# A change to a kernel

A Trainium2 kernel in Tile. Each change is traced through the code before it is run; then its result is given, and at the end why.

## The reference

~~~python
import jax, jax.numpy as jnp
from jax import lax
import numpy as np
D_MODEL = 1024
BATCH = 1
SEQ = 1024
DEPTH = 2
CHUNK = 64
N_MIXERS = 2
FOX_HEADS = 8
FOX_HEAD_DIM = D_MODEL // FOX_HEADS
Q_BLOCK = 128
RET_HEADS = 4
RET_QK_DIM = D_MODEL // RET_HEADS
RET_V_DIM = 2 * D_MODEL // RET_HEADS
D_FF = -(-8 * D_MODEL // (3 * 256)) * 256
ROPE_BASE = 10000.0
EPS = 1e-6
N_FOX_LAYERS = (DEPTH + 1) // 2
N_RET_LAYERS = DEPTH // 2
kernel_name = "fox_retnet_interleaved_trunk"
def rmsnorm(x, g):
    xf = x.astype(jnp.float32)
    y = xf * lax.rsqrt(jnp.mean(xf * xf, axis=-1, keepdims=True) + EPS)
    return (y * g.astype(jnp.float32)).astype(x.dtype)
def forgetting_attention(h, w_in, b_f, w_out):
    B, S, _ = h.shape
    H, dh = FOX_HEADS, FOX_HEAD_DIM
    proj = h @ w_in
    q = proj[..., :D_MODEL].reshape(B, S, H, dh).transpose(0, 2, 1, 3)
    k = proj[..., D_MODEL:2 * D_MODEL].reshape(B, S, H, dh).transpose(0, 2, 1, 3)
    v = proj[..., 2 * D_MODEL:3 * D_MODEL].reshape(B, S, H, dh).transpose(0, 2, 1, 3)
    log_f = jax.nn.log_sigmoid((proj[..., 3 * D_MODEL:] + b_f).astype(jnp.float32))
    c = jnp.cumsum(log_f, axis=1).transpose(0, 2, 1)
    nb = S // Q_BLOCK
    qb = q.reshape(B, H, nb, Q_BLOCK, dh).transpose(2, 0, 1, 3, 4)
    cb = c.reshape(B, H, nb, Q_BLOCK).transpose(2, 0, 1, 3)
    pos = jnp.arange(S)
    qpos = pos.reshape(nb, Q_BLOCK)
    scale = dh ** -0.5
    def block(args):
        qi, ci, pi = args
        s = jnp.einsum('bhqd,bhkd->bhqk', qi, k).astype(jnp.float32) * scale
        s = s + (ci[..., :, None] - c[:, :, None, :])
        s = jnp.where(pi[:, None] >= pos[None, :], s, -jnp.inf)
        p = jax.nn.softmax(s, axis=-1).astype(v.dtype)
        return jnp.einsum('bhqk,bhkd->bhqd', p, v)
    o = lax.map(block, (qb, cb, qpos))
    o = o.transpose(1, 0, 3, 2, 4).reshape(B, S, H * dh)
    return o @ w_out
def rotate(t, cos, sin):
    half = t.shape[-1] // 2
    t1, t2 = t[..., :half], t[..., half:]
    return jnp.concatenate([t1 * cos - t2 * sin, t1 * sin + t2 * cos], axis=-1)
def retention(h, w_in, w_out):
    B, S, _ = h.shape
    H, dk, dv, C = RET_HEADS, RET_QK_DIM, RET_V_DIM, CHUNK
    N = S // C
    proj = h @ w_in
    q = proj[..., :D_MODEL].reshape(B, S, H, dk)
    k = proj[..., D_MODEL:2 * D_MODEL].reshape(B, S, H, dk)
    v = proj[..., 2 * D_MODEL:4 * D_MODEL].reshape(B, S, H, dv)
    g = proj[..., 4 * D_MODEL:]
    half = dk // 2
    inv = ROPE_BASE ** (-jnp.arange(half, dtype=jnp.float32) / half)
    ang = jnp.arange(S, dtype=jnp.float32)[:, None] * inv[None, :]
    cos, sin = jnp.cos(ang)[:, None, :], jnp.sin(ang)[:, None, :]
    q = rotate(q.astype(jnp.float32), cos, sin)
    k = rotate(k.astype(jnp.float32), cos, sin) * (dk ** -0.5)
    v = v.astype(jnp.float32)
    log_gamma = jnp.log(jnp.asarray(1.0 - 2.0 ** (-5.0 - np.arange(H)), dtype=jnp.float32))
    idx = jnp.arange(C, dtype=jnp.float32)
    d_intra = jnp.exp(log_gamma[:, None, None] * jnp.abs(idx[:, None] - idx[None, :]))
    q_decay = jnp.exp(log_gamma[:, None] * (idx[None, :] + 1.0))
    k_decay = jnp.exp(log_gamma[:, None] * (C - 1.0 - idx[None, :]))
    chunk_decay = jnp.exp(log_gamma * C)
    to_chunks = lambda t: t.reshape(B, N, C, H, t.shape[-1]).transpose(1, 0, 3, 2, 4)
    qc, kc, vc = to_chunks(q), to_chunks(k), to_chunks(v)
    def step(state, inp):
        qi, ki, vi = inp
        a = jnp.einsum('bhid,bhjd->bhij', qi, ki) * d_intra
        inner = jnp.einsum('bhij,bhjv->bhiv', a, vi)
        cross = jnp.einsum('bhid,bhdv->bhiv', qi, state) * q_decay[None, :, :, None]
        new_state = state * chunk_decay[None, :, None, None] + jnp.einsum(
            'bhjd,bhjv->bhdv', ki * k_decay[None, :, :, None], vi)
        return new_state, inner + cross
    state0 = jnp.zeros((B, H, dk, dv), jnp.float32)
    _, y = lax.scan(step, state0, (qc, kc, vc))
    y = y.transpose(1, 0, 3, 2, 4).reshape(B, S, H, dv)
    mu = jnp.mean(y, axis=-1, keepdims=True)
    var = jnp.mean(jnp.square(y - mu), axis=-1, keepdims=True)
    y = ((y - mu) * lax.rsqrt(var + EPS)).reshape(B, S, H * dv).astype(h.dtype)
    return (jax.nn.silu(g) * y) @ w_out
def swiglu(h, w_in, w_out):
    gu = h @ w_in
    return (jax.nn.silu(gu[..., :D_FF]) * gu[..., D_FF:]) @ w_out
def setup_inputs(seed: int = 0) -> dict:
    key = jax.random.key(seed)
    ks = jax.random.split(key, 12)
    f32 = jnp.float32
    x = jax.random.normal(ks[0], (BATCH, SEQ, D_MODEL), f32)
    norm_mix = 1.0 + 0.02 * jax.random.normal(ks[1], (DEPTH, D_MODEL), f32)
    norm_ffn = 1.0 + 0.02 * jax.random.normal(ks[2], (DEPTH, D_MODEL), f32)
    fox_w_in = jax.random.normal(ks[3], (N_FOX_LAYERS, D_MODEL, 3 * D_MODEL + FOX_HEADS), f32) * D_MODEL ** -0.5
    fox_b_f = 3.0 + 0.5 * jax.random.normal(ks[4], (N_FOX_LAYERS, FOX_HEADS), f32)
    fox_w_out = jax.random.normal(ks[5], (N_FOX_LAYERS, D_MODEL, D_MODEL), f32) * D_MODEL ** -0.5
    ret_w_in = jax.random.normal(ks[6], (N_RET_LAYERS, D_MODEL, 6 * D_MODEL), f32) * D_MODEL ** -0.5
    ret_w_out = jax.random.normal(ks[7], (N_RET_LAYERS, 2 * D_MODEL, D_MODEL), f32) * (2 * D_MODEL) ** -0.5
    ffn_w_in = jax.random.normal(ks[8], (DEPTH, D_MODEL, 2 * D_FF), f32) * D_MODEL ** -0.5
    ffn_w_out = jax.random.normal(ks[9], (DEPTH, D_FF, D_MODEL), f32) * D_FF ** -0.5
    final_norm = 1.0 + 0.02 * jax.random.normal(ks[10], (D_MODEL,), f32)
    return {"x": x, "norm_mix": norm_mix, "norm_ffn": norm_ffn,
            "fox_w_in": fox_w_in, "fox_b_f": fox_b_f, "fox_w_out": fox_w_out,
            "ret_w_in": ret_w_in, "ret_w_out": ret_w_out,
            "ffn_w_in": ffn_w_in, "ffn_w_out": ffn_w_out, "final_norm": final_norm}
def reference(x, norm_mix, norm_ffn, fox_w_in, fox_b_f, fox_w_out, ret_w_in, ret_w_out,
              ffn_w_in, ffn_w_out, final_norm):
    for i in range(DEPTH):
        h = rmsnorm(x, norm_mix[i])
        j = i // N_MIXERS
        if i % N_MIXERS == 0:
            x = x + forgetting_attention(h, fox_w_in[j], fox_b_f[j], fox_w_out[j])
        else:
            x = x + retention(h, ret_w_in[j], ret_w_out[j])
        h = rmsnorm(x, norm_ffn[i])
        x = x + swiglu(h, ffn_w_in[i], ffn_w_out[i])
    return rmsnorm(x, final_norm)
_drawn_inputs = setup_inputs
def setup_inputs(seed=0):
    import zlib
    import numpy as np
    out = dict(_drawn_inputs(seed))
    spreads = {}
    factors = {}
    for name, (base, spread) in spreads.items():
        noise = np.random.default_rng([zlib.crc32(name.encode()), seed]).standard_normal(out[name].shape)
        drawn = base * np.exp(spread * noise) if base else spread * noise
        out[name] = __import__('jax').numpy.asarray(drawn.astype(out[name].dtype))
    for name, factor in factors.items():
        out[name] = (out[name] * factor).astype(out[name].dtype)
    return out
~~~

## The kernel

This version passes the check below. Parts that the changes do not touch are left out, as marked.

~~~python
from contextlib import ExitStack
import numpy as np
import concourse.bass as bass
import concourse.bass_isa as bass_isa
import concourse.tile as tile
from concourse import mybir
from concourse._compat import with_exitstack
F32 = mybir.dt.float32
F32R = mybir.dt.float32r
AF = mybir.ActivationFunctionType
ALU = mybir.AluOpType
PSUM = bass.MemoryType.PSUM
DRAM = bass.MemoryType.DRAM
P = 128
S = 1024
D = 1024
KT = D // P
H = 512
TB = S // P
EPS = 1e-6
FOX_HEADS = 8
RET_HEADS = 4
# ... lines 23 to 27 left out
def trunk(ctx, tc, nc, d, out):
    cp = ctx.enter_context(tc.tile_pool(name="cp", bufs=1))
    yp = ctx.enter_context(tc.tile_pool(name="yp", bufs=16))
    dp = ctx.enter_context(tc.tile_pool(name="dp", bufs=1, space=DRAM))
# ... lines 32 to 37 left out
    zero = cp.tile([P, P], F32, tag="zero", name="zero")
    nc.scalar.activation(zero, ones, AF.Copy, scale=0.0)
    gains = cp.tile([P, 5, KT], F32, tag="gains", name="gains")
# ... lines 41 to 43 left out
    def nm(s):
        cnt[0] += 1
        return f"{s}_{cnt[0]}"
    def small(shape, tag, bufs=2):
        return cp.tile(shape, F32, tag=tag, name=nm(tag), bufs=bufs)
    def wload(src, width=512):
        st = wp.tile([P, 512 + 16], F32, tag="st", name=nm("st"), bufs=2)[:, :width]
        nc.sync.dma_start(st, src)
        hi = wp.tile([P, 512 + 16], F32R, tag="wh", name=nm("wh"))[:, :width]
        lo = wp.tile([P, 512 + 16], F32R, tag="wl", name=nm("wl"))[:, :width]
        nc.scalar.copy(hi, st)
        nc.vector.tensor_tensor(lo, st, hi.bitcast(F32), op=ALU.subtract)
# ... lines 56 to 63 left out
    def split(hi, lo, src):
        nc.scalar.copy(hi, src)
        nc.vector.tensor_tensor(lo, src, hi.bitcast(F32), op=ALU.subtract)
# ... lines 67 to 69 left out
    def mm3(ps, wts, acts, cols, first=True, last=True):
# ... lines 71 to 77 left out
    HALF = (slice(0, H), slice(H, S))
    class Norm:
        def __init__(self, gi, pool, tag, acc_tag, bufs=2):
            self.gi, self.pool, self.tag, self.bufs = gi, pool, tag, bufs
            self.acc = [pool.tile([P, H], F32, tag=acc_tag, name=nm("acc"), bufs=2) for _ in range(2)]
            self.xg = []
            self.n = [0, 0]
        def feed(self, kt, halves, hi_lo=True):
            if hi_lo:
                g = gains[:, self.gi, kt:kt + 1]
                hi, lo = xtile()
                for h in range(2):
                    nc.scalar.activation(hi[:, HALF[h]], halves[h], AF.Copy, scale=g)
                    nc.vector.scalar_tensor_tensor(lo[:, HALF[h]], halves[h], g, hi[:, HALF[h]].bitcast(F32),
                                                   op0=ALU.mult, op1=ALU.subtract)
                self.xg.append((hi, lo))
# ... lines 94 to 97 left out
                q = self.pool.tile([P, H], F32, tag=self.tag, name=nm("sq"), bufs=self.bufs)
# ... lines 99 to 101 left out
    def rsqrt(v, n, r2=None):
        sd = small([P, n], "rs_a")
        nc.scalar.activation(sd, v, AF.Sqrt)
        r = small([P, n], "rs_b")
        nc.vector.reciprocal(r, sd)
        t = small([P, n], "rs_c")
        nc.vector.tensor_tensor(t, r, r, op=ALU.mult)
        nc.vector.tensor_tensor(t, t, v, op=ALU.mult)
        nc.vector.tensor_scalar(t, t, -0.5, 1.5, op0=ALU.mult, op1=ALU.add)
        if r2 is None:
            r2 = small([P, n], "rs_d")
        nc.vector.tensor_tensor(r2, r, t, op=ALU.mult)
        return r2
    def colsum(acc, mp, mtag):
        ps = mp.tile([P, H], F32, tag=mtag, name=nm("cs"))
        for b in range(4):
            nc.tensor.matmul(ps[:, b:b + 1], acc[:, b * P:(b + 1) * P], ones[:, 0:1], start=True, stop=True)
        return ps
    def rows(col, mp, mtag):
        ps = mp.tile([P, H], F32, tag=mtag, name=nm("rw"))
        for b in range(4):
            nc.tensor.matmul(ps[:, b * P:(b + 1) * P], col[:, b:b + 1].to_broadcast([P, P]), ident,
                             start=True, stop=True)
        return ps
    def rms(norm, mp, mtag, halves=(0, 1)):
# ... lines 127 to 136 left out
    xd = [dp.tile([P, S], F32, tag=f"xd{k}", name=f"xd{k}") for k in range(KT)]
    xd2 = [dp.tile([P, S], F32, tag=f"xe{k}", name=f"xe{k}") for k in range(KT)]
    with ExitStack() as fs:
        fp = fs.enter_context(tc.tile_pool(name="fox", bufs=2, reuse_waits="tile"))
        ap_ = fs.enter_context(tc.tile_pool(name="xg", bufs=KT, reuse_waits="tile"))
        wp = fs.enter_context(tc.tile_pool(name="wp", bufs=5, reuse_waits="tile"))
        mp = fs.enter_context(tc.tile_pool(name="foxp", bufs=1, space=PSUM, reuse_waits="tile"))
        od = [[dp.tile([P, S], F32, tag=f"od{h}{s}", name=f"od{h}{s}") for s in "hl"] for h in range(FOX_HEADS)]
        def mm_ps():
            return mp.tile([P, H], F32, tag="mm", name=nm("mm"), bufs=3)
        def half(tag, bufs=2):
# ... lines 148 to 150 left out
        norm = Norm(0, fp, "acc", "mx")
        wk0 = None
        x0 = []
        for kt in range(KT):
            xs = []
# ... lines 156 to 163 left out
        xg = norm.xg
# ... lines 165 to 170 left out
        def k_head(h):
            kh = fp.tile([P, S], F32R, tag="kh", name=nm("kh"))
            kl = fp.tile([P, S], F32R, tag="kl", name=nm("kl"))
            proj_head(2 * h + 1, lambda b, ps: split(kh[:, HALF[b]], kl[:, HALF[b]], ps))
            return kh, kl
        def q_head(h):
            qh = fp.tile([P, S], F32R, tag="qh", name=nm("qh"))
            ql = fp.tile([P, S], F32R, tag="ql", name=nm("ql"))
# ... lines 179 to 184 left out
        def v_pair(p, rc):
            ws = []
            wid = VF0 if p == 0 else 256
            src = d["fox_v0"] if p == 0 else d["fox_v"][p - 1]
# ... lines 189 to 191 left out
            vs = []
            z = small([P, TB, FOX_HEADS], "fz", 1) if p == 0 else None
            for b in range(TB):
                ps = mm_ps()
                tk = slice(b * P, (b + 1) * P)
                for k in range(KT):
                    xh, xl = xg[k]
                    wh, wl = ws[k]
# ... lines 200 to 202 left out
                vh = fp.tile([P, 256], F32R, tag="vh", name=nm("vh"), bufs=12)
                vl = fp.tile([P, 256], F32R, tag="vl", name=nm("vl"), bufs=12)
# ... lines 205 to 211 left out
        def decay_bias(z):
# ... lines 213 to 217 left out
            s2 = small([P, n], "f_s2", 1)
# ... lines 219 to 236 left out
            ps = mp.tile([P, H], F32, tag="ms", name=nm("c"))
# ... lines 238 to 254 left out
        def attend(h, kk, qq, vs, dk, rks):
            kh, kl = kk
            qh_, ql_ = qq
            vc = slice((h % 2) * P, (h % 2 + 1) * P)
            for qb in range(2):
# ... lines 260 to 262 left out
                for kb in range(nkb):
                    dg = kb - 4 * qb
                    c0 = max(0, min(dg, 2)) * P
                    ps = mp.tile([P, H], F32, tag="st", name=nm("st"), bufs=2)
# ... lines 267 to 290 left out
                acc = half("acc")
                for kb, (t, c0) in enumerate(ts):
# ... lines 293 to 297 left out
                    vh, vl = vs[kb]
# ... lines 299 to 334 left out
        kk = k_head(0)
        ident = const("ident", [P, P])
        for kt in range(KT):
# ... lines 338 to 343 left out
        qq = q_head(0)
        rks = small([P, TB], "rks", 1)
        nc.vector.tensor_scalar(rks, rc, P ** -0.5, None, op0=ALU.mult)
        vs, z = v_pair(0, rc)
        dk = decay_bias(z)
        for h in range(FOX_HEADS):
            if h > 0:
                kk, qq = k_head(h), q_head(h)
                if h % 2 == 0:
                    vs, _ = v_pair(h // 2, rc)
# ... lines 354 to 357 left out
        norm = Norm(1, fp, "acc", "mx")
        xs = []
# ... lines 360 to 376 left out
    sp = ctx.enter_context(tc.tile_pool(name="sp", bufs=6, reuse_waits="tile"))
    mp = ctx.enter_context(tc.tile_pool(name="mp", bufs=1, space=PSUM, reuse_waits="tile"))
    NB = 7
    def bu(s="b"):
        return bp.tile([P, H], F32R, tag="b", name=nm(s))
    def mm_ps():
        return mp.tile([P, H], F32, tag="mm", name=nm("mm"), bufs=NB)
    def qu(s):
        return yq.tile([P, H], F32, tag="q", name=nm(s))
    def bsplit(src, g=None):
        hi, lo = bu(), bu()
        if g is None:
            split(hi, lo, src)
        else:
            nc.scalar.activation(hi, src, AF.Copy, scale=g)
            nc.vector.scalar_tensor_tensor(lo, src, g, hi.bitcast(F32), op0=ALU.mult, op1=ALU.subtract)
        return hi, lo
    class Combos:
        NAMES = ("B11", "T2", "T1", "B21", "T3", "B22", "T4")
        def __init__(self, gi):
# ... lines 397 to 406 stand in the diff
            nc.vector.tensor_tensor(t1, e[1], e[0], op=ALU.subtract)
            nc.vector.tensor_tensor(t2, o[1], t1, op=ALU.subtract)
            self.t["T2"][j] = bsplit(t2)
            self.t["T1"][j] = bsplit(t1)
            nc.vector.tensor_tensor(e[1], o[1], e[1], op=ALU.subtract)
            nc.vector.tensor_tensor(e[0], o[0], t2, op=ALU.subtract)
            self.rest.append({"B21": o[0], "T3": e[1], "B22": o[1], "T4": e[0]})
        def finish(self):
            for n in self.NAMES[3:]:
                for j in range(4):
                    self.t[n][j] = bsplit(self.rest[j][n])
        def get(self, n):
            return self.t[n]
    class Stored:
        def __init__(self, name):
            self.d = {n: dp.tile([P, 4 * H], F32, tag=name + n, name=name + n) for n in Combos.NAMES}
            self.t = {}
        def put(self, j, e, o):
            t1, t2, t4 = qu("t1"), qu("t2"), qu("t4")
            nc.vector.tensor_tensor(t1, e[1], e[0], op=ALU.subtract)
            nc.vector.tensor_tensor(t2, o[1], t1, op=ALU.subtract)
            nc.vector.tensor_tensor(e[1], o[1], e[1], op=ALU.subtract)
            nc.vector.tensor_tensor(t4, o[0], t2, op=ALU.subtract)
            for n, t in zip(Combos.NAMES, (e[0], t2, t1, o[0], e[1], o[1], t4)):
                nc.sync.dma_start(self.d[n][:, j * H:(j + 1) * H], t)
        def get(self, n):
            if n not in self.t:
                self.t[n] = []
                for i in range(2):
                    st = sp.tile([P, 1024], F32, tag="st", name=nm("st"), bufs=5)
                    nc.sync.dma_start(st, self.d[n][:, i * 1024:(i + 1) * 1024])
                    self.t[n] += [bsplit(st[:, HALF[j]]) for j in range(2)]
            return self.t[n]
    def wsplit(src):
        hi = sp.tile([P, 512], F32R, tag="wh", name=nm("wh"))
        lo = sp.tile([P, 512], F32R, tag="wl", name=nm("wl"))
        split(hi, lo, src)
# ... lines 444 to 449 stand in the diff
                nc.sync.dma_start(st, src[:, i * 1024:(i + 1) * 1024])
# ... lines 451 to 462 stand in the diff
                return wsplit(self.s2)
            if n == "S1":
                return wsplit(self.s1)
            if n == "S3":
                nc.vector.tensor_tensor(self.a21, self.a11, self.a21, op=ALU.subtract)
                return wsplit(self.a21)
            if n == "A12":
                return wsplit(self.a12)
            if n == "S4":
                nc.vector.tensor_tensor(self.s2, self.a12, self.s2, op=ALU.subtract)
                return wsplit(self.s2)
            return wsplit(self.a22)
    PRODUCTS = (("A11", "B11", "a"), ("S2", "T2", "b"), ("S1", "T1", "c"), ("S3", "T3", "b"),
                ("A12", "B21", "a"), ("S4", "B22", "c"), ("A22", "T4", "b"))
    def yu(s):
# ... lines 478 to 487 stand in the diff
            new = bk not in self.banks
            if new:
                self.banks[bk] = mm_ps()
            ps = self.banks[bk]
            for j in range(4):
                js = slice(j * P, (j + 1) * P)
                th, tl = tt[j]
                f = new and j == 0
                nc.tensor.matmul(ps, hi[:, js], th, start=f, stop=False, skip_group_check=not new)
                nc.tensor.matmul(ps, hi[:, js], tl, start=False, stop=False, skip_group_check=not new)
                nc.tensor.matmul(ps, lo[:, js], th, start=False, stop=(j == 3), skip_group_check=not new)
    def pair_acc(src, X, y, first):
        prod = Products(src, X)
        banks = prod.banks
        if first:
            y.update({n: yu(n) for n in ("11", "12", "21", "22")}, p=qu("p"))
        def add(n, bk):
            nc.vector.tensor_tensor(y[n], banks[bk], y[n], op=ALU.add)
        def put(n, bk):
            nc.scalar.copy(y[n], banks[bk]) if first else add(n, bk)
# ... lines 508 to 521 left out
    def paired_out(wsrc, stored, scale_rows, xold):
        ys = [{} for _ in range(4)]
        out = [[None, None] for _ in range(KT)]
        for g, X in enumerate(stored):
            for n in range(4):
                y = ys[n]
                pair_acc(wsrc[g, n], X, y, g == 0)
                if g < len(stored) - 1:
                    continue
                for q in ("12", "21", "22"):
                    nc.vector.tensor_tensor(y[q], y[q], y["p"], op=ALU.add)
                for i in range(2):
                    for h in range(2):
                        u = y[f"{i + 1}{h + 1}"]
                        if scale_rows:
                            nc.vector.tensor_tensor(u, u, R[:, HALF[h]], op=ALU.mult)
                        xo = sp.tile([P, H], F32, tag="xo", name=nm("xo"), bufs=2)
                        nc.sync.dma_start(xo, xold[2 * n + i][:, HALF[h]])
                        nc.vector.tensor_tensor(u, u, xo, op=ALU.add)
                        out[2 * n + i][h] = u
        return out
    def pair_T(src, X):
        prod = Products(src, X)
        banks = prod.banks
# ... lines 546 to 555 left out
        c22 = yu("c22")
# ... lines 557 to 563 left out
    def pair_N(srcs, X):
        ws = [Blocks(s) for s in srcs]
        banks = {}
        def prod(n, t, bk):
# ... lines 568 to 571 left out
            for s in range(2):
                ps = banks[bk][s]
                for b in range(2):
                    o = ps[:, b * 256:(b + 1) * 256]
                    tk = slice((2 * s + b) * P, (2 * s + b + 1) * P)
                    for j in range(4):
                        hi, lo = parts[j // 2]
                        js = slice(j % 2 * 256, (j % 2 + 1) * 256)
# ... lines 580 to 592 left out
        u2, u3, c22 = [[yu(x), yu(x)] for x in ("u2", "u3", "c22")]
# ... lines 594 to 609 left out
    def wtile2(src, nk):
        parts = []
        for k in range(0, nk, 4):
            n = min(4, nk - k)
            st = sp.tile([P, 1024], F32, tag="st", name=nm("st"), bufs=5)
            nc.sync.dma_start(st[:, :n * P], src[:, k * P:(k + n) * P])
            hi = sp.tile([P, 512], F32R, tag="wh", name=nm("wh"))
            lo = sp.tile([P, 512], F32R, tag="wl", name=nm("wl"))
            split(hi[:, :n * P], lo[:, :n * P], st[:, :n * P])
            parts += [(hi[:, j * P:(j + 1) * P], lo[:, j * P:(j + 1) * P]) for j in range(n)]
        return parts
    def mm_u(ps, wts, acts, h):
        n = len(wts)
        for k in range(n):
            wh, wl = wts[k]
            xh, xl = acts[k][h]
# ... lines 626 to 643 stand in the diff
                u = y[n][h]
                nc.vector.tensor_tensor(u, ps, u, op=ALU.add)
                norm.square(h, u)
                nc.sync.dma_start(xnew[n][:, HALF[h]], u)
# ... lines 648 to 659 stand in the diff
            nc.scalar.activation(t, t, AF.Silu)
            nc.vector.tensor_tensor(c12, c12, R[:, HALF[1]], op=ALU.mult)
            nc.scalar.activation(c12, c12, AF.Silu)
            nc.vector.tensor_tensor(c21, c21, t, op=ALU.mult)
            nc.vector.tensor_tensor(c22, c22, c12, op=ALU.mult)
            if f < 16:
                if f % 2 == 0:
                    even = (c21, c22)
                else:
                    stored[f // 8].put(f % 8 // 2, even, (c21, c22))
                continue
            nc.vector.tensor_tensor(c21, c21, R[:, HALF[0]], op=ALU.mult)
            nc.vector.tensor_tensor(c22, c22, R[:, HALF[1]], op=ALU.mult)
            nc.sync.dma_start(ad[f - 16][:, HALF[0]], c21)
            nc.sync.dma_start(ad[f - 16][:, HALF[1]], c22)
        y = paired_out(d["ffn_out_pairs"][i], stored, True, xold)
# ... lines 676 to 682 stand in the diff
            w = []
            for k in (0, 4):
                wid = min(4, len(ad) - k) * P
                st = sp.tile([P, 1024], F32, tag="st", name=nm("st"), bufs=5)[:, :wid]
                nc.sync.dma_start(st, wsrc[n, :, k * P:k * P + wid])
                hi, lo = bu()[:, :wid], bu()[:, :wid]
                split(hi, lo, st)
                w += [(hi[:, j * P:(j + 1) * P], lo[:, j * P:(j + 1) * P]) for j in range(wid // P)]
            ws.append(w)
        for h in range(2):
            for n in range(KT):
                u = y[n][h]
                ps = mm_ps()
                mm_u(ps, ws[n], acts, h)
                nc.vector.tensor_tensor(u, ps, u, op=ALU.add)
                norm.square(h, u)
            rms(norm, mp, "ms", (h,))
            for n in range(KT):
                u = y[n][h]
                nc.vector.scalar_tensor_tensor(u, u, gains[:, 4, n:n + 1], R[:, HALF[h]],
                                               op0=ALU.mult, op1=ALU.mult)
                nc.sync.dma_start(out[:, n, HALF[h]], u)
# ... lines 705 to 719 stand in the diff
        nc.sync.dma_start(cos[h], d["ret_cos"][:, HALF[h]])
        nc.sync.dma_start(sin[h], d["ret_sin"][:, HALF[h]])
    def rotated(src, dst):
        c11, c12, c21, c22, t = pair_T(src, X)
        for h, (t1, t2) in enumerate(((c11, c21), (c12, c22))):
            m1, m2 = yu("m1"), yu("m2")
            m3 = t if h == 0 else yu("m3")
            nc.vector.tensor_tensor(m1, t1, cos[h], op=ALU.mult)
            nc.vector.tensor_tensor(m2, t1, sin[h], op=ALU.mult)
            nc.vector.tensor_tensor(m3, t2, sin[h], op=ALU.mult)
            nc.vector.tensor_tensor(t2, t2, cos[h], op=ALU.mult)
            nc.gpsimd.tensor_tensor(m1, m1, m3, op=ALU.subtract)
            nc.gpsimd.tensor_tensor(m2, m2, t2, op=ALU.add)
            nc.sync.dma_start(dst[0][:, HALF[h]], m1)
            nc.sync.dma_start(dst[1][:, HALF[h]], m2)
# ... lines 735 to 742 left out
    def gates(p):
        c11, c12, c21, c22, t = pair_T(d["ret_g"][p], X)
        if p == 0:
            rcs.append(rms(nrm, mp, "ms"))
        for k, h, c in ((0, 0, c11), (0, 1, c12), (1, 0, c21), (1, 1, c22)):
            o = t if c is c11 else c
            nc.vector.tensor_tensor(o, c, R[:, HALF[h]], op=ALU.mult)
            nc.scalar.activation(o, o, AF.Silu)
# ... lines 751 to 757 stand in the diff
        gates(2 * h + 1)
    rc = rcs[0]
    r2 = small([P, TB], "r2", 1)
    nc.vector.tensor_tensor(r2, rc, rc, op=ALU.mult)
    kap = small([P, RET_HEADS, TB], "kap", 1)
    rho = small([P, RET_HEADS, TB], "rho", 1)
    rho2 = small([P, RET_HEADS, TB], "rho2", 1)
    for h in range(RET_HEADS):
        nc.vector.tensor_tensor(kap[:, h, :], gpn[:, 0, h, :], r2, op=ALU.mult)
        nc.vector.tensor_tensor(rho[:, h, :], gpn[:, 1, h, :], rc, op=ALU.mult)
    nc.vector.tensor_tensor(rho2, rho, rho, op=ALU.mult)
    mask = qu("mask")
    nc.sync.dma_start(mask, d["ret_mask"])
    def load_v(h, b):
        st = sp.tile([P, 1024], F32, tag="st", name=nm("st"), bufs=5)[:, :512]
# ... lines 773 to 775 left out
        nc.scalar.activation(hi, st, AF.Copy, accum_out=sm)
        m = small([P, 1], "vmean", 3)
        nc.vector.tensor_scalar(m, sm, -1.0 / 512, None, op0=ALU.mult)
        nc.scalar.activation(hi, st, AF.Identity, bias=m)
        nc.vector.scalar_tensor_tensor(lo, st, m, hi.bitcast(F32), op0=ALU.add, op1=ALU.subtract)
        return hi, lo
    def load_k(h):
        ks, kf = [], []
        for e in range(2):
            st = sp.tile([P, 1024], F32, tag="st", name=nm("st"), bufs=5)
# ... lines 786 to 788 left out
        kt = []
        for i in range(2):
# ... lines 791 to 803 left out
            kt += [(hi[:, b * 256:(b + 1) * 256], lo[:, b * 256:(b + 1) * 256]) for b in range(2)]
        return ks, kt
    def state(kt, vv):
        r = []
        for e in range(2):
            ps = mm_ps()
            es = slice(e * P, (e + 1) * P)
            for b in range(4):
                kh, kl = kt[b]
                vh, vl = vv[b]
                nc.tensor.matmul(ps, kh[:, es], vh, start=(b == 0), stop=False)
                nc.tensor.matmul(ps, kh[:, es], vl, start=False, stop=False)
# ... lines 816 to 907 stand in the diff
        w.reshape(k // P, P, n // width, width).transpose(2, 1, 0, 3).reshape(n // width, P, (k // P) * width))
def _alt(w, i):
    k, n = w.shape
    return w.reshape(k, n // 256, 2, P)[:, :, i].reshape(k, n // 2)
def _quad(u, v, js):
    r = [w.reshape(KT // 2, 2, P, -1)[list(js)].transpose(2, 1, 0, 3).reshape(P, 2, -1) for w in (u, v)]
    return np.ascontiguousarray(np.concatenate(r, axis=1).reshape(P, -1))
def _pairs(u, v, width):
    n = u.shape[1] // width
    return np.stack([_quad(u[:, i * width:(i + 1) * width], v[:, i * width:(i + 1) * width], range(4)) for i in range(n)])
def _col_pairs(w):
    return _pairs(_alt(w, 0), _alt(w, 1), P)
# ... lines 920 to 939 left out
def kernel(**inputs):
# ... lines 941 to 943 left out
    arr = _constants()
# ... lines 945 to 952 left out
    qk = _cols(fw[:, :2 * D], P)
    arr["fox_qk"] = np.ascontiguousarray(qk.reshape(2, FOX_HEADS, P, D).transpose(1, 0, 2, 3).reshape(16, P, D))
    arr["fox_v0"] = _cols(np.concatenate([fw[:, 2 * D:2 * D + 256], fw[:, 3 * D:]], axis=1), VF0)[0]
    arr["fox_v"] = _cols(fw[:, 2 * D + 256:3 * D], 256)
    arr["fox_o"] = _cols(a["fox_w_out"][0], P)
    arr["ffn_in"] = np.stack([_pairs(w[:, :DFF], w[:, DFF:], P) for w in a["ffn_w_in"]])
    arr["ffn_out"] = np.stack([_cols(w[2 * D:], P) for w in a["ffn_w_out"]])
    arr["ffn_out_pairs"] = np.stack([[_col_pairs(w[g * D:(g + 1) * D]) for g in range(2)] for w in a["ffn_w_out"]])
    rw = a["ret_w_in"][0]
    q, k, v, g = rw[:, :D], rw[:, D:2 * D], rw[:, 2 * D:4 * D], rw[:, 4 * D:]
    qk = np.stack([_col_pairs(m) for m in (q, k)], axis=1)
    arr["ret_qk"] = np.ascontiguousarray(qk.reshape(2 * RET_HEADS, P, 2 * D))
# ... lines 965 to 972 stand in the diff
    with tile.TileContext(nc, schedule_with_timeline_sim=True) as tc:
        trunk(tc, nc, d, out)
    r = run_bass_kernel_spmd(nc, [arr], core_ids=[0])
    o = r.results[0]["outT"]
    return np.ascontiguousarray(o.transpose(1, 0, 2).reshape(D, S).T)[None]
~~~

## The check

Each version is built for the chip and then run in the instruction-level simulator with its race detector on. The run must end, and the outputs must be finite and agree with the reference within bounds. A version can fail by a data race, a semaphore race, a deadlock, NaN or inf, wrong values, a read of memory that it has not written, or a refusal by the build. The simulator fills memory that was never written with NaN and refuses most reads of bytes that still belong to an earlier tile. Tile gives a tile its slot at its first write; tiles of one tag take their slots in the order in which the code first writes them, while other ready work may be reordered; a deadlock over slots is found when the kernel is built.

## Change 1, to the kernel above

~~~diff
--- before.py
+++ after.py
@@ -397,10 +397,13 @@
             self.gi = gi
             self.t = {n: [None] * 4 for n in self.NAMES}
             self.rest = []
-        def feed(self, j, e, o):
-            for k, u in ((2 * j, e), (2 * j + 1, o)):
+        def feed(self, j, e, o, fresh=True):
+            def gained(k, u):
+                t = [qu("xg") if k == 0 else yu("xg") for _ in range(2)] if fresh else u
                 for h in range(2):
-                    nc.scalar.activation(u[h], u[h], AF.Copy, scale=gains[:, self.gi, k:k + 1])
+                    nc.scalar.activation(t[h], u[h], AF.Copy, scale=gains[:, self.gi, k:k + 1])
+                return t
+            e, o = gained(2 * j, e), gained(2 * j + 1, o)
             t1 = sp.tile([P, H], F32, tag="sc", name=nm("t1"), bufs=4)
             t2 = sp.tile([P, H], F32, tag="sc", name=nm("t2"), bufs=4)
             self.t["B11"][j] = bsplit(e[0])
@@ -444,6 +447,7 @@
         return hi, lo
     class Blocks:
         def __init__(self, src):
+            self.s1, self.ready = None, {}
             sts = []
             for i in range(2):
                 st = sp.tile([P, 1024], F32, tag="st", name=nm("st"), bufs=5)
@@ -451,12 +455,21 @@
                 sts.append(st)
             self.a11, self.a12 = sts[0][:, 0:512], sts[0][:, 512:1024]
             self.a21, self.a22 = sts[1][:, 0:512], sts[1][:, 512:1024]
-        def sums(self):
-            self.s1 = sp.tile([P, 512], F32, tag="sc", name=nm("s1"), bufs=4)
-            self.s2 = sp.tile([P, 512], F32, tag="sc", name=nm("s2"), bufs=4)
+        def sums(self, early=False):
+            if early:
+                self.s1, self.s2 = qu("s1"), qu("s2")
+            else:
+                self.s1 = sp.tile([P, 512], F32, tag="sc", name=nm("s1"), bufs=4)
+                self.s2 = sp.tile([P, 512], F32, tag="sc", name=nm("s2"), bufs=4)
             nc.vector.tensor_tensor(self.s1, self.a21, self.a22, op=ALU.add)
             nc.vector.tensor_tensor(self.s2, self.s1, self.a11, op=ALU.subtract)
+        def early(self):
+            self.ready["A11"] = wsplit(self.a11)
+            self.sums(True)
+            self.ready["S2"] = wsplit(self.s2)
         def get(self, n):
+            if n in self.ready:
+                return self.ready[n]
             if n == "A11":
                 return wsplit(self.a11)
             if n == "S2":
@@ -478,10 +491,10 @@
         return yp.tile([P, H], F32, tag="y", name=nm(s))
     class Products:
         def __init__(self, src, X):
-            self.w, self.X, self.banks = Blocks(src), X, {}
+            self.w, self.X, self.banks = src if isinstance(src, Blocks) else Blocks(src), X, {}
         def __call__(self, i):
             n, t, bk = PRODUCTS[i]
-            if n == "S2":
+            if n == "S2" and not self.w.s1:
                 self.w.sums()
             hi, lo = self.w.get(n)
             tt = self.X.get(t)
@@ -626,18 +639,25 @@
             nc.tensor.matmul(ps, wh, xh, start=(k == 0), stop=False)
             nc.tensor.matmul(ps, wh, xl, start=False, stop=False)
             nc.tensor.matmul(ps, wl, xh, start=False, stop=(k == n - 1))
-    def load_units(src):
+    def load_units(src, gate=None):
         r = []
         st = sp.tile([P, 1024], F32, tag="st", name=nm("st"), bufs=5)
         nc.sync.dma_start(st, src)
+        if gate is not None:
+            gt = sp.tile([P, 1024], F32, tag="st", name=nm("st"), bufs=5)
+            nc.sync.dma_start(gt, gate)
+            nc.vector.tensor_tensor(st, st, gt, op=ALU.mult)
         for h in range(2):
             r.append(bsplit(st[:, HALF[h]]))
         return r
-    def out_proj(wsrc, y, acts, xnew, gi):
+    def out_proj(wsrc, y, acts, xnew, gi, nextw):
         norm = Norm(gi, sp, "sc", "sacc", 4)
         X = Combos(gi)
         for n in range(KT):
-            w = wtile2(wsrc[n], len(acts))
+            if n == KT - 1:
+                nw = Blocks(nextw)
+                nw.early()
+            w = wtile2(wsrc[n, :, -len(acts) * P:], len(acts))
             for h in range(2):
                 ps = mm_ps()
                 mm_u(ps, w, acts, h)
@@ -648,12 +668,12 @@
             if n % 2:
                 X.feed(n // 2, y[n - 1], y[n])
         X.finish()
-        return X, norm
-    def ffn(i, X, nrm, xold, xnew, last):
+        return X, norm, nw
+    def ffn(i, X, nrm, xold, xnew, last, nw):
         ad = [dp.tile([P, S], F32, tag=f"ad{i}_{f}", name=f"ad{i}_{f}") for f in range(16, FT)]
         stored = [Stored(f"ac{i}_{g}_") for g in range(2)]
         for f in range(FT):
-            c11, c12, c21, c22, t = pair_T(d["ffn_in"][i, f], X)
+            c11, c12, c21, c22, t = pair_T(nw if f == 0 and nw else d["ffn_in"][i, f], X)
             if f == 0:
                 rms(nrm, mp, "ms")
             nc.vector.tensor_tensor(t, c11, R[:, HALF[0]], op=ALU.mult)
@@ -676,7 +696,7 @@
         wsrc = d["ffn_out"][i]
         acts = [load_units(t) for t in ad]
         if not last:
-            return out_proj(wsrc, y, acts, xnew, 2)
+            return out_proj(wsrc, y, acts, xnew, 2, d["ret_qk"][1])
         norm = Norm(4, sp, "sc", "sacc", 4)
         ws = []
         for n in range(KT):
@@ -705,15 +725,14 @@
         return None
     X = Combos(1)
     for j in range(4):
-        X.feed(j, xs[2 * j], xs[2 * j + 1])
+        X.feed(j, xs[2 * j], xs[2 * j + 1], False)
     X.finish()
-    X, nrm = ffn(0, X, norm, xd, xd2, False)
+    X, nrm, nw = ffn(0, X, norm, xd, xd2, False, None)
     qd = [[dp.tile([P, S], F32, tag=f"qd{k}", name=f"qd{k}") for k in range(2 * h, 2 * h + 2)] for h in range(RET_HEADS)]
     kd = [[dp.tile([P, S], F32, tag=f"kd{k}", name=f"kd{k}") for k in range(2 * h, 2 * h + 2)] for h in range(RET_HEADS)]
     vd = [dp.tile([P, 2 * D], F32, tag=f"vd{k}", name=f"vd{k}") for k in range(TB)]
     gd = [dp.tile([P, S], F32, tag=f"gd{k}", name=f"gd{k}") for k in range(16)]
-    zd = [dp.tile([P, S], F32, tag=f"zd{k}", name=f"zd{k}") for k in range(8, 16)]
-    zst = Stored("zs")
+    zd = [dp.tile([P, S], F32, tag=f"zd{k}", name=f"zd{k}") for k in range(16)]
     gpn = const("ret_gpn", [P, 2, RET_HEADS, TB])
     cos, sin = [qu("cos") for _ in range(2)], [qu("sin") for _ in range(2)]
     for h in range(2):
@@ -751,7 +770,7 @@
             nc.sync.dma_start(gd[2 * p + k][:, HALF[h]], o)
     rcs = []
     for h in range(RET_HEADS):
-        rotated(d["ret_qk"][2 * h + 1], kd[h])
+        rotated(nw if h == 0 else d["ret_qk"][1 + 2 * h], kd[h])
         gates(2 * h)
         rotated(d["ret_qk"][2 * h], qd[h])
         values(h)
@@ -816,92 +835,123 @@
                 nc.tensor.matmul(ps, kl[:, es], vh, start=False, stop=(b == 3))
             r.append(bsplit(ps))
         return r
-    for h in range(RET_HEADS):
+    heads = {}
+    def prepare(h):
         kk, kt = load_k(h)
         qq = [load_units(qd[h][e]) for e in range(2)]
         vv = [load_v(h, b) for b in range(TB)]
-        zy = []
-        st_ = state(kt, vv)
-        for ib in range(2):
-            yps = [mp.tile([P, H], F32, tag="mm", name=nm("y"), bufs=NB) for _ in range(4)]
-            if ib == 1:
-                for vt in range(4):
-                    vs = slice(vt * P, (vt + 1) * P)
-                    for e in range(2):
-                        sh, sl = st_[e]
-                        qh, ql = qq[e][1]
-                        nc.tensor.matmul(yps[vt], sh[:, vs], qh, start=(e == 0), stop=False)
-                        nc.tensor.matmul(yps[vt], sh[:, vs], ql, start=False, stop=False)
-                        nc.tensor.matmul(yps[vt], sl[:, vs], qh, start=False, stop=False)
-            for dg in range(4):
-                jb = 4 * ib + dg
-                c0 = min(dg, 2) * P
-                ps = mm_ps()
-                js = slice(jb % 4 * P, (jb % 4 + 1) * P)
-                for e in range(2):
-                    kh, kl = kk[e][jb // 4]
-                    qh, ql = qq[e][ib]
-                    nc.tensor.matmul(ps[:, c0:], kh[:, js], qh[:, c0:], start=(e == 0), stop=False)
-                    nc.tensor.matmul(ps[:, c0:], kh[:, js], ql[:, c0:], start=False, stop=False)
-                    nc.tensor.matmul(ps[:, c0:], kl[:, js], qh[:, c0:], start=False, stop=(e == 1))
-                ah = sp.tile([P, H], F32R, tag="wh", name=nm("ah"))
-                al = sp.tile([P, H], F32R, tag="wl", name=nm("al"))
-                kc = kap[:, h, jb:jb + 1]
-                if dg == 3:
-                    zs = slice(c0, c0 + P)
-                    nc.scalar.copy(ah[:, zs], zero)
-                    nc.vector.tensor_copy(al[:, zs], zero)
-                ds_ = slice(dg * P, (dg + 1) * P)
-                tmp = sp.tile([P, H], F32, tag="sc", name=nm("atd"), bufs=4)[:, :P]
-                nc.vector.scalar_tensor_tensor(tmp, ps[:, ds_], kc, mask[:, h * P:(h + 1) * P],
-                                               op0=ALU.mult, op1=ALU.mult)
-                split(ah[:, ds_], al[:, ds_], tmp)
-                c1 = (dg + 1) * P
-                if c1 < H:
-                    nc.scalar.activation(ah[:, c1:], ps[:, c1:], AF.Copy, scale=kc)
-                    nc.vector.scalar_tensor_tensor(al[:, c1:], ps[:, c1:], kc, ah[:, c1:].bitcast(F32),
-                                                   op0=ALU.mult, op1=ALU.subtract)
-                vh, vl = vv[jb]
-                for vt in range(4):
-                    vs = slice(vt * P, (vt + 1) * P)
-                    nc.tensor.matmul(yps[vt][:, c0:], vh[:, vs], ah[:, c0:], start=(jb == 0), stop=False)
-                    nc.tensor.matmul(yps[vt][:, c0:], vh[:, vs], al[:, c0:], start=False, stop=False)
-                    nc.tensor.matmul(yps[vt][:, c0:], vl[:, vs], ah[:, c0:], start=False, stop=(dg == 3))
-            acc = sp.tile([P, H], F32, tag="sacc", name=nm("yacc"), bufs=2)
-            ys = []
-            for vt in range(4):
-                if vt == 0:
-                    nc.scalar.activation(acc, yps[vt], AF.Square)
-                else:
-                    sq = yu("sq")
-                    nc.scalar.activation(sq, yps[vt], AF.Square)
-                    nc.vector.tensor_tensor(acc, acc, sq, op=ALU.add)
-                y = yu("yt")
-                nc.scalar.copy(y, yps[vt])
-                ys.append(y)
-            cs = colsum(acc, mp, "ms")
-            var = small([P, 4], "yv")
-            rs = slice(4 * ib, 4 * ib + 4)
-            nc.vector.scalar_tensor_tensor(var, cs[:, 0:4], 1.0 / 512, rho2[:, h, rs], op0=ALU.mult, op1=ALU.mult)
-            nc.vector.tensor_scalar(var, var, EPS, None, op0=ALU.add)
-            r = rsqrt(var, 4)
-            fac = small([P, 4], "yf")
-            nc.vector.tensor_tensor(fac, r, rho[:, h, rs], op=ALU.mult)
-            fb = rows(fac, mp, "ms")
-            for vt in range(4):
+        heads[h] = [kk, kt, qq, vv, None, []]
+    def scores(h, ib, dg):
+        kk, _, qq = heads[h][:3]
+        jb = 4 * ib + dg
+        c0 = min(dg, 2) * P
+        ps = mm_ps()
+        js = slice(dg * P, (dg + 1) * P)
+        for e in range(2):
+            kh, kl = kk[e][ib]
+            qh, ql = qq[e][ib]
+            nc.tensor.matmul(ps[:, c0:], kh[:, js], qh[:, c0:], start=(e == 0), stop=False)
+            nc.tensor.matmul(ps[:, c0:], kh[:, js], ql[:, c0:], start=False, stop=False)
+            nc.tensor.matmul(ps[:, c0:], kl[:, js], qh[:, c0:], start=False, stop=(e == 1))
+        ah = sp.tile([P, H], F32R, tag="wh", name=nm("ah"))
+        al = sp.tile([P, H], F32R, tag="wl", name=nm("al"))
+        kc = kap[:, h, jb:jb + 1]
+        if dg == 3:
+            zs = slice(c0, c0 + P)
+            nc.scalar.copy(ah[:, zs], zero)
+            nc.vector.tensor_copy(al[:, zs], zero)
+        ds_ = slice(dg * P, (dg + 1) * P)
+        tmp = sp.tile([P, H], F32, tag="sc", name=nm("atd"), bufs=4)[:, :P]
+        nc.vector.scalar_tensor_tensor(tmp, ps[:, ds_], kc, mask[:, h * P:(h + 1) * P], op0=ALU.mult, op1=ALU.mult)
+        split(ah[:, ds_], al[:, ds_], tmp)
+        c1 = (dg + 1) * P
+        if c1 < H:
+            nc.scalar.activation(ah[:, c1:], ps[:, c1:], AF.Copy, scale=kc)
+            nc.vector.scalar_tensor_tensor(al[:, c1:], ps[:, c1:], kc, ah[:, c1:].bitcast(F32),
+                                           op0=ALU.mult, op1=ALU.subtract)
+        return ah, al
+    def weighted(h, ib, dg, a, yps):
+        ah, al = a
+        vh, vl = heads[h][3][4 * ib + dg]
+        c0 = min(dg, 2) * P
+        for vt in range(4):
+            vs = slice(vt * P, (vt + 1) * P)
+            nc.tensor.matmul(yps[vt][:, c0:], vh[:, vs], ah[:, c0:], start=(ib == 0 and dg == 0), stop=False)
+            nc.tensor.matmul(yps[vt][:, c0:], vh[:, vs], al[:, c0:], start=False, stop=False)
+            nc.tensor.matmul(yps[vt][:, c0:], vl[:, vs], ah[:, c0:], start=False, stop=(dg == 3))
+    def crossed(h, yps):
+        qq, st_ = heads[h][2], heads[h][4]
+        for vt in range(4):
+            vs = slice(vt * P, (vt + 1) * P)
+            for e in range(2):
+                sh, sl = st_[e]
+                qh, ql = qq[e][1]
+                nc.tensor.matmul(yps[vt], sh[:, vs], qh, start=(e == 0), stop=False)
+                nc.tensor.matmul(yps[vt], sh[:, vs], ql, start=False, stop=False)
+                nc.tensor.matmul(yps[vt], sl[:, vs], qh, start=False, stop=False)
+    def finish(h, ib, yps):
+        acc = sp.tile([P, H], F32, tag="sacc", name=nm("yacc"), bufs=2)
+        ys = []
+        for vt in range(4):
+            y = yu("yt")
+            nc.scalar.copy(y, yps[vt])
+            if vt == 0:
+                nc.scalar.activation(acc, y, AF.Square)
+            else:
+                sq = yu("sq")
+                nc.scalar.activation(sq, y, AF.Square)
+                nc.vector.tensor_tensor(acc, acc, sq, op=ALU.add)
+            ys.append(y)
+        cs = colsum(acc, mp, "ms")
+        var = small([P, 4], "yv")
+        rs = slice(4 * ib, 4 * ib + 4)
+        nc.vector.scalar_tensor_tensor(var, cs[:, 0:4], 1.0 / 512, rho2[:, h, rs], op0=ALU.mult, op1=ALU.mult)
+        nc.vector.tensor_scalar(var, var, EPS, None, op0=ALU.add)
+        r = rsqrt(var, 4)
+        fac = small([P, 4], "yf")
+        nc.vector.tensor_tensor(fac, r, rho[:, h, rs], op=ALU.mult)
+        fb = rows(fac, mp, "ms")
+        for vt in range(4):
+            nc.vector.tensor_tensor(ys[vt], ys[vt], fb, op=ALU.mult)
+            if h < 1:
                 g = yu("g")
                 nc.sync.dma_start(g, gd[4 * h + vt][:, HALF[ib]])
-                nc.vector.tensor_tensor(ys[vt], ys[vt], fb, op=ALU.mult)
                 nc.vector.tensor_tensor(ys[vt], ys[vt], g, op=ALU.mult)
-                if h >= 2:
-                    nc.sync.dma_start(zd[4 * h + vt - 8][:, HALF[ib]], ys[vt])
-            zy.append(ys)
-        if h < 2:
-            for i in range(2):
-                zst.put(2 * h + i, (zy[0][2 * i], zy[1][2 * i]), (zy[0][2 * i + 1], zy[1][2 * i + 1]))
-    y = paired_out(d["ret_o_pairs"], [zst], False, xd2)
-    X, nrm = out_proj(d["ret_o"], y, [load_units(t) for t in zd], xd, 3)
-    ffn(1, X, nrm, xd, None, True)
+            nc.sync.dma_start(zd[4 * h + vt][:, HALF[ib]], ys[vt])
+    prepare(0)
+    heads[0][4] = state(heads[0][1], heads[0][3])
+    stages = [(h, ib) for h in range(RET_HEADS) for ib in range(2)]
+    a = [scores(0, 0, dg) for dg in range(4)]
+    for i, (h, ib) in enumerate(stages):
+        nxt = stages[i + 1] if i < 7 else None
+        if ib == 1 and nxt:
+            prepare(h + 1)
+        yps = [mm_ps() for _ in range(4)]
+        if ib == 1:
+            crossed(h, yps)
+        an = []
+        for dg in range(4):
+            if nxt:
+                an.append(scores(*nxt, dg))
+            weighted(h, ib, dg, a[dg], yps)
+        a = an
+        finish(h, ib, yps)
+        if ib == 1 and nxt:
+            heads[h + 1][4] = state(heads[h + 1][1], heads[h + 1][3])
+    zg = list(zip(zd, [None] * (4 * 1) + gd[4 * 1:]))
+    y = [[None, None] for _ in range(KT)]
+    acts = [load_units(*t) for t in zg[:8]]
+    for n in range(KT):
+        w = wtile2(d["ret_o"][n], 8)
+        for h in range(2):
+            ps = mm_ps()
+            mm_u(ps, w, acts, h)
+            y[n][h] = yu("y")
+            xo = sp.tile([P, H], F32, tag="xo", name=nm("xo"), bufs=2)
+            nc.sync.dma_start(xo, xd2[n][:, HALF[h]])
+            nc.vector.tensor_tensor(y[n][h], ps, xo, op=ALU.add)
+    X, nrm, nw = out_proj(d["ret_o"], y, [load_units(*t) for t in zg[8:]], xd, 3, d["ffn_in"][1, 0])
+    ffn(1, X, nrm, xd, None, True, nw)
 def _cols(w, width):
     k, n = w.shape
     return np.ascontiguousarray(
@@ -965,8 +1015,7 @@
     arr["ret_g"] = _col_pairs(g)
     vv = [v[:, s * 256:(s + 1) * 256] for s in range(2 * RET_HEADS)]
     arr["ret_v"] = np.stack([_quad(vv[2 * h], vv[2 * h + 1], js) for h in range(RET_HEADS) for js in ((0, 1), (2, 3))])
-    arr["ret_o"] = _cols(a["ret_w_out"][0][D:], P)
-    arr["ret_o_pairs"] = _col_pairs(a["ret_w_out"][0][:D])[None]
+    arr["ret_o"] = _cols(a["ret_w_out"][0], P)
     nc = bacc.Bacc("TRN2", target_bir_lowering=False, num_devices=1, dynamic_dma_scratch_size=1024)
     d = {k: nc.dram_tensor(k, v.shape, mybir.dt.from_np(v.dtype), kind="ExternalInput").ap() for k, v in arr.items()}
     out = nc.dram_tensor("outT", (P, KT, S), F32, kind="ExternalOutput").ap()
~~~

### Trace

1. Hunks in order.
 - `Combos.feed` gains `fresh`: gained halves go to new `qu`/`yu` tiles (tags "q", "y").
 - `Blocks` gains `s1`, `ready`, `early`. Early sums sit in "q", early splits in "wh"/"wl".
 - `Products` accepts a `Blocks`.
 - `load_units` takes a gate (second "st" tile and a multiply).
 - `out_proj` takes `nextw`, prefetches at n = 7, and slices the last `len(acts)` blocks of weights.
 - `ffn` and `rotated` take `nw`.
 - `zd` grows to 16 DRAM tiles and `zst` goes.
 - Retention becomes a pipeline of 8 stages ("b", "wh", "wl", "mm", "y").
 - The paired product for the first 8 z tiles becomes a plain one. `ret_o` holds all 2048 rows.

2. Feed: can the fresh tiles exhaust "y"? `yp` has 16 slots, and on entry to `out_proj` y holds 8×2 = 16 tiles. First trip, n = 1: `gained(0, ...)` writes two "q" tiles. y[0] then has no further reader: its square, its DMA to `xnew` and the gain copy are all issued. `gained(1, ...)` takes y[0]'s two slots. Middle, j = 1: k = 2 takes y[1]'s slots and k = 3 takes y[2]'s. Last: k = 7 takes y[6]'s, and y[7] leaves two free. `self.rest` keeps 16 tiles to `finish`, 2 in "q" and 14 in "y". The choice `qu("xg") if k == 0` makes the rotation exact. The later in-place subtracts touch only the fresh tiles, so `norm.square(h, u)` and the DMA still see ungained values.

3. The False path in the fox phase has `t = u`, so it writes in place as before.

4. Early blocks: are values consumed after being overwritten? `early` splits A11, computes s1 = a21 + a22 and s2 = s1 − a11, then splits S2. S3 later overwrites a21 and S4 overwrites s2; both come after the sums and after the S2 split in code order, and Tile tracks those hazards. `if n == "S2" and not self.w.s1` skips a second sum. For ordinary blocks `self.s1 = None` and sums run at S2, before S1 and S4. The values are the same.

5. Slots for the prefetch. "st" has 5: `nw` keeps 2, one of them until A22, and `wtile2` takes 2 that its own split releases. "wh"/"wl" have 6: `ready` holds 2 and the n = 7 weights 2, so 4. The next user of these tags is the first `pair_T`, which reads A11 and S2 and releases them. No allocation in between needs all six.

6. Is `nw` the right block? `ffn(0)` returns `d["ret_qk"][1]`, and `rotated(nw if h == 0 ...)` would have used index 1 + 0 = 1. The second `out_proj` prefetches `d["ffn_in"][1, 0]`, consumed at i = 1, f = 0. `ffn(0, ..., None)` falls back to the DRAM source. All are [128, 2048].

7. "q" slots: at the first rotation xg (2), s1, s2, cos (2), sin (2) pass through this tag. xg is released by `finish`; s1 and s2 by the S1 and S4 splits. The `yq` count and the body of `pair_T` are left out. `paired_out` keeps four "p" tiles, so four slots are needed in any case. With four, xg and s1/s2 fit, cos takes xg's slots, and sin waits for S1 and S4, neither of which reads sin. Whether another "q" tile inside `pair_T` sits between is unprinted, so this stays an open risk and no cycle follows from the visible lines.

8. Weights. DFF = 2816, so `ffn_out` has 768 rows and 6 blocks; `-len(acts) * P` = −768 is the whole row. `ret_o` has 2048 columns per n: `wtile2(d["ret_o"][n], 8)` reads 0..1023 and the slice from −1024 reads the rest. The negative slice start is ordinary Python slicing, though no printed line shows the AP accepting it.

9. Gates. `finish` multiplies by gd only for h < 1, tiles 0..3. `zg` pairs None with 0..3 and gd[4..15] with zd[4..15]. Each z tile is gated exactly once, with the same index 4h + vt as before. `load_units` writes both st and gt by DMA before the multiply; Tile orders these.

10. Pipeline, first trip. `prepare(0)`, state and four scores of (0,0) precede stage 0. Stage 0 emits scores(0,1,0), then weighted(0,0,0), and so on. "wh" holds a[0..3] plus one new = 5; weighted frees one before the next score, so the peak is 5 of 6, and "wl" likewise. Middle, stage 1 (0,1): `prepare(1)`, crossed(0) using the state set at the start, then scores(1,0,dg). Those need only kk and qq of head 1. State(1) follows finish(0,1) and is first read by crossed(1) in stage 3. Last, stage 7: `nxt` is None, so only weighted and finish run.

11. "b" count while two heads overlap. A head takes kk 8, kt 4, qq 8, vv 16, state 4, counting one split pair per printed half or entry (part of `load_k` and `load_v` is left out). When `prepare(1)` is written, head 0's kk and kt are already in their last reads. What remains is qq[e][1] 4, vv[4..7] 8 and state 4 = 16. With 36 new ones this is 52. `Combos` alone keeps 7×4×2 = 56 "b" tiles, so 52 fits. Later z acts take 32, and the second 32 are written in code order after the last reads of the first; 32 + 24 combos equals the former 56.

12. PSUM: "mm" has 7 banks and "ms" 1. A stage holds 4 yps plus rolling score banks, each released by its evacuation. At dg = 0 the next score is written before yps: 1 + 4 = 5. The former stage's yps are freed by `nc.scalar.copy(y, yps[vt])`, which waits for nothing of the next stage. Does interleaving break accumulation? The Trainium skill's PSUM page says a starting matmul clears the bits of its whole bank, so other banks are untouched. Each yps tile is one 2 KiB bank with one start: `ib == 0 and dg == 0` with c0 = 0 covers all 512 columns, and for ib = 1 `crossed` starts with e == 0 over the full width. Scores start at c0 and only columns c0 on are read.

13. Indices in scores: `kk[e][ib]` equals the former jb // 4, and js from dg equals jb % 4. For dg = 3, c0 = 256; columns 256..383 are zeroed, 384..511 split from tmp, so no unwritten column is read. For dg = 2, 256..383 come from tmp and 384..511 from the activation.

14. finish: yt 4, sq 3, g 4 are "y" tiles, within 16, and Square now reads the SBUF copy, the same values. The `zd` reads follow the half writes through tracked DRAM tiles. The 16 new `yu("y")` fill `yp` after those are released. `xd2` supplies the residual and `xd` is rewritten only afterwards, so no stale bytes.

15. Operand rules: all new multiplies and copies are on ScalarE or VectorE with SBUF data or one PSUM input. No GpSimd operand touches PSUM.

16. Weighing: no fault follows from the printed lines. The riskiest access is the rotation through 16 "y" slots in `feed`, closed by `qu("xg") if k == 0`. The residual doubts are the unprinted "q" count and the negative slice. The forecast is a pass; a deadlock over "q" would be the next likeliest.

Verdict before the run: it passes the check (chance of passing: 77 in 100).

### Result

The version passed the check.

## Why change 1 passed

A near version gave wrong values:

~~~text
output 0 (1, 1024, 1024): relative error 5.169e-01 (under 2e-2 is asked for); farthest at (0, 30, 22): -1.5033419132232666 for 1.0913670063018799
~~~

From that version to this one (the hunks that bear on the fault; 9 others are left out):

~~~diff
--- before.py
+++ after.py
@@ -898,10 +914,9 @@
         for vt in range(4):
             nc.vector.tensor_tensor(ys[vt], ys[vt], fb, op=ALU.mult)
-            if True:
-                nc.sync.dma_start(zd[4 * h + vt][:, HALF[ib]], ys[vt])
-                continue
-            g = yu("g")
-            nc.sync.dma_start(g, gd[4 * h + vt][:, HALF[ib]])
-            nc.vector.tensor_tensor(ys[vt], ys[vt], g, op=ALU.mult)
+            if h < 1:
+                g = yu("g")
+                nc.sync.dma_start(g, gd[4 * h + vt][:, HALF[ib]])
+                nc.vector.tensor_tensor(ys[vt], ys[vt], g, op=ALU.mult)
+            nc.sync.dma_start(zd[4 * h + vt][:, HALF[ib]], ys[vt])
     prepare(0)
     heads[0][4] = state(heads[0][1], heads[0][3])
@@ -924,6 +939,7 @@
         if ib == 1 and nxt:
             heads[h + 1][4] = state(heads[h + 1][1], heads[h + 1][3])
+    zg = list(zip(zd, [None] * (4 * 1) + gd[4 * 1:]))
     y = [[None, None] for _ in range(KT)]
-    acts = [load_units(t) for t in zd[:8]]
+    acts = [load_units(*t) for t in zg[:8]]
     for n in range(KT):
         w = wtile2(d["ret_o"][n], 8)
@@ -935,6 +951,6 @@
             nc.sync.dma_start(xo, xd2[n][:, HALF[h]])
             nc.vector.tensor_tensor(y[n][h], ps, xo, op=ALU.add)
-    X, nrm = out_proj(d["ret_o"], y, [load_units(z, g) for z, g in zip(zd[8:], gd[8:])], xd, 3)
-    ffn(1, X, nrm, xd, None, True)
+    X, nrm, nw = out_proj(d["ret_o"], y, [load_units(*t) for t in zg[8:]], xd, 3, d["ffn_in"][1, 0])
+    ffn(1, X, nrm, xd, None, True, nw)
 def _cols(w, width):
     k, n = w.shape
~~~

The place most easily broken is the gate bookkeeping: each of the 16 `zd` tiles must be multiplied by its `gd` tile exactly once, although the multiply is now split between `finish` and `load_units`. The passing version gates head 0 (tiles 0 to 3) under `if h < 1:` before the store. It gates tiles 4 to 15 at load through `zg = list(zip(zd, [None] * (4 * 1) + gd[4 * 1:]))`, which supplies 4 `None` entries and then 12 gates; both `acts` and `out_proj` take their pairs from `zg`.

The near version's `if True:` with `continue` stored every tile ungated and left the multiply dead. Its loads gated only the upper half: `zip(zd[8:], gd[8:])`, while `[load_units(t) for t in zd[:8]]` passed no gate. Tiles 0 to 7, heads 0 and 1, therefore reached `ret_o` without silu(g). Nothing is unwritten or unordered there, so the run ends with finite values and "relative error 5.169e-01". The message names no tile; the code fixes the cause. The deciding rule is from the code: the reference's `jax.nn.silu(g) * y` covers all heads. The other printed differences only hand on the prefetched block `nw`; the 9 left-out hunks are not shown and are stated not to bear on the fault.

On a chip. No chip run of this version is shown, and a pass in the simulator leaves that open.

The trace in hindsight. The forecast was right. Step 9 decided it: it paired `None` with tiles 0 to 3 and counted each gate once, which is what the near version lacks. Step 10 is false at "so only weighted and finish run": stage 7 is (3, 1), so `if ib == 1:` also runs `crossed`. Step 12 is false for half the stages at "At dg = 0 the next score is written before yps": with ib = 1, `crossed` writes the four yps first; the count of 5 banks of 7 still holds. Step 7 is false at "cos takes xg's slots, and sin waits for S1 and S4": the DMAs in `for h in range(2):` write `cos[0]`, `sin[0]`, `cos[1]`, `sin[1]` in that order, so with four slots `cos[0]` and `sin[0]` take xg's slots and `cos[1]` and `sin[1]` wait; that no cycle follows still holds. Step 16 ranked the "y" rotation as riskiest, but the near run broke at the gates. The pass settles the doubts over "q" (step 7) and the negative slice (step 8). Steps 7 and 11 leaned on left-out lines.

To carry over. When a factor is moved from a producer to a consumer for only some tiles, list for every tile index where the factor is applied, and check that each gets it exactly once in both consumer loads.
